# A change to a kernel

A Trainium2 kernel in Tile. Each change is traced through the code before it is run; then its result is given, and at the end why.

## The inputs

From the reference program:

~~~python
D_MODEL = 1024
BATCH = 1
SEQ = 1024
DEPTH = 1
GRID_W = 64
CTX_LEN = 256
N_MOD = 6
EPS = 1e-6
NEG_INF = -1e30
HEAD_DIM = 64
NA_WIDTH = D_MODEL // 2
NA_HEADS = NA_WIDTH // HEAD_DIM
LRU_WIDTH = D_MODEL // 4
LRU_HEADS = 4
LRU_BLOCK = LRU_WIDTH // LRU_HEADS
SC_WIDTH = D_MODEL - NA_WIDTH - LRU_WIDTH
COL_Q = 0
COL_K = COL_Q + NA_WIDTH
COL_V = COL_K + NA_WIDTH
COL_RX = COL_V + NA_WIDTH
COL_RG = COL_RX + LRU_WIDTH
COL_SB = COL_RG + LRU_WIDTH
COL_SC = COL_SB + SC_WIDTH
COL_SX = COL_SC + SC_WIDTH
IN_WIDTH = COL_SX + SC_WIDTH
LRU_CONV = 4
LRU_CONV_LEFT = 2
RG_C = 8.0
SC_CONV = 3
SC_CONV_LEFT = 1
WIN_R = 8
WIN_C = 16
Q_COLS = 16
K_COLS = 32
N_EXPERTS = 16
N_GROUPS = 4
E_PER_GROUP = N_EXPERTS // N_GROUPS
TOP_K = 2
D_EXPERT = 512
kernel_name = 'hybrid_na_rglru_shortconv_moe_dit'
~~~

The reference program's inputs, by name, type and shape:

~~~text
x: float32 [1, 1024, 1024]
c: float32 [1, 1024]
ctx: float32 [1, 256, 1024]
c_ctx: float32 [1024]
w_ada: float32 [1, 1024, 6144]
b_ada: float32 [1, 6144]
norm_mix_g: float32 [1, 1024]
w_in: float32 [1, 1024, 2816]
lru_conv_w: float32 [1, 4, 256]
lru_conv_b: float32 [1, 256]
rg_w: float32 [1, 2, 2, 4, 64, 64]
rg_b: float32 [1, 2, 2, 256]
rg_lam: float32 [1, 2, 256]
na_rpb: float32 [1, 8, 15, 31]
sc_conv_w: float32 [1, 3, 256]
sc_conv_b: float32 [1, 256]
mix_out_g: float32 [1, 1024]
w_out: float32 [1, 1024, 1024]
norm_ffn_g: float32 [1, 1024]
w_router: float32 [1024, 16]
b_router: float32 [16]
w_gate: float32 [1, 16, 1024, 512]
w_up: float32 [1, 16, 1024, 512]
w_down: float32 [1, 16, 512, 1024]
final_g: float32 [1024]
~~~

## The kernel

This version passes the check below. Parts that the changes do not touch are left out, as marked.

~~~python
from contextlib import ExitStack
import numpy as np
import concourse.bass as bass
import concourse.tile as tile
from concourse import mybir
F32 = mybir.dt.float32
F32R = mybir.dt.float32r
I32 = mybir.dt.int32
U32 = mybir.dt.uint32
AF = mybir.ActivationFunctionType
ALU = mybir.AluOpType
AX = mybir.AxisListType
PSUM = bass.MemoryType.PSUM
DRAM = bass.MemoryType.DRAM
P = 128
D = 1024
KD = D // P
T = 1024
C = 256
TA = T + C
TL = T + 2 * P
NE = 16
# ... lines 23 to 35 left out
def rev(ap):
    dims = [list(d) for d in ap.ap]
# ... lines 38 to 46 left out
class Kernel:
    def __init__(self, tc, a, dbg=None):
        self.tc, self.nc, self.a, self.dbg = tc, tc.nc, a, dbg or {}
        self.V, self.S, self.G, self.E = self.nc.vector, self.nc.scalar, self.nc.gpsimd, self.nc.tensor
# ... lines 51 to 55 left out
    def load(self, out, in_, eng=None):
        return (eng or self.nc.sync).dma_start(out=out, in_=in_)
# ... lines 58 to 64 left out
    def rsqrt_mean(self, ms, n):
        self.V.tensor_scalar(ms, ms, 1.0 / n, EPS, op0=ALU.mult, op1=ALU.add)
        self.G.tensor_tensor(out=ms, in0=ms, in1=self.half[:, 0:1].to_broadcast(list(ms.shape)), op=ALU.pow)
    def run(self):
        tc, nc, a, V = self.tc, self.nc, self.a, self.V
        with ExitStack() as es:
            const = es.enter_context(self.pool("const", bufs=1))
            dram = es.enter_context(self.pool("dram", space=DRAM, bufs=1))
            vec = const.tile([P, P], F32, name="vec")
            V.memset(vec, 0.0)
            self.load(vec[0:V_N, :], a["vecs"])
            cst = self.cst = const.tile([P, C_N], F32, name="cst")
            self.load(cst, a["cst"])
            self.vec = vec
# ... lines 79 to 82 left out
            self.vt = const.tile([P, P], F32, name="vt")
# ... lines 84 to 86 left out
            self.over, self.done, self.order, self.cnts = (const.tile([1, n], I32, name=c) for c, n in (
                ("over", NE), ("done", NE), ("order", NE), ("cnts", 7)))
# ... lines 89 to 92 left out
            self.mod_d = dram.tile([4, D], F32, name="mod_d")
            self.acc_d = dram.tile([T + P, D], F32, name="acc_d")
            self.h2_d = dram.tile([T, D], F32, name="h2_d")
            self.list_d = dram.tile([NE * TL, 2], I32, name="list_d")
# ... lines 97 to 117 left out
    def start(self):
        a, V, S, G, E = self.a, self.V, self.S, self.G, self.E
        ident, vt, sil = self.ident, self.vt, self.sil
        self.win, self.ws, self.acc = {}, {}, {}
        with self.pool("xp", side="right") as xp:
# ... lines 123 to 142 left out
            E.transpose(pv[:, 0:P], self.vec, ident)
            V.tensor_copy(vt, pv[:, 0:P])
            sg = self.lc
            S.activation(sg, vt[:, 0:16], AF.Exp, scale=-1.0)
            V.tensor_scalar_add(sg, sg, 1.0)
            V.reciprocal(sg, sg)
            V.tensor_mul(sil, vt[:, 0:16], sg)
# ... lines 150 to 162 left out
            def weigh(j):
# ... lines 164 to 168 left out
                for w, k0 in ((1, KA + KG), (0, 0)):
                    V.tensor_scalar_mul(mc[w], wk(k0), sv(w, k0))
                    for k in range(k0 + 1, KV):
                        V.scalar_tensor_tensor(out=mc[w], in0=wk(k), scalar=sv(w, k), in1=mc[w], op0=ALU.mult, op1=ALU.add)
                for k in range(KA, KA + KG):
                    G.tensor_scalar_mul(mt[0][:, 0], wk(k), sv(1, k))
                    G.tensor_add(out=mc[1], in0=mc[1], in1=mt[0][:, 0])
                for k in range(KA):
                    G.tensor_add(out=mc[1], in0=mc[1], in1=mt[1][:, k])
# ... lines 178 to 187 left out
            def mods(j, pm):
                md = xp.tile([P, 2, 2], F32, name="md", bufs=2)
                V.tensor_tensor(out=md, in0=pm, in1=vt[:, V_BA + j:V_BA + 16:8, None].to_broadcast([P, 2, 2]), op=ALU.add)
                am = xp.tile([P, 2], F32, name="am", bufs=3)
                V.tensor_scalar(am, md[:, 1, :], 1.0, vt[:, V_GM + j:V_GM + j + 1], op0=ALU.add, op1=ALU.mult)
# ... lines 193 to 221 left out
            self.split_w(0, G)
# ... lines 223 to 227 left out
            self.split_w(1, G)
# ... lines 229 to 265 left out
    def steps(self, i, g, k0, k1):
# ... lines 267 to 271 left out
        for k in range(k0, k1):
            r = self.hc[k] if g == 2 else self.h[k][:, :, o:o + n]
            for q, (l, m) in enumerate(((whi, 0), (whi, 1), (wlo, 0))):
                self.E.matmul(ps[:, 0:n], l[:, k, :], r[:, m, :], start=(k == 0 and q == 0), stop=(k == KD - 1 and q == 2))
        return o, n, ps[:, 0:n]
    def lru_consts(self):
        a, V, S, G, vt, lc = self.a, self.V, self.S, self.G, self.vt, self.lc
        z, u, s, q = (lc[:, 4 * i:4 * i + 4] for i in range(4))
        V.tensor_scalar_mul(z, vt[:, V_LAM:V_LAM + 4], -1.0)
        V.scalar_tensor_tensor(out=u, in0=z, scalar=-1.0, in1=z, op0=ALU.mult, op1=ALU.min)
# ... lines 282 to 292 left out
        V.scalar_tensor_tensor(out=q, in0=q, scalar=2.0, in1=z, op0=ALU.mult, op1=ALU.add)
        V.tensor_scalar_mul(lc[:, 0:4], q, 4.0)
        V.tensor_scalar_mul(lc[:, 4:8], q, -4.0)
        V.tensor_scalar_mul(self.hb, vt[:, V_RB:V_RB + 8], 0.5)
        gw = self.gw = self.vp.tile([P, 8, P], F32, name="gw", bufs=1)
        G.memset(gw, 0.0)
# ... lines 299 to 301 left out
    def inproj(self, hc_es):
        a, V, S, G, E = self.a, self.V, self.S, self.G, self.E
        vt, lc, hb, ones, ident = self.vt, self.lc, self.hb, self.ones, self.ident
# ... lines 305 to 310 left out
        def pump(*queues):
            for tasks in queues:
                for t in list(tasks):
                    if next(t, 0) == 0:
# ... lines 315 to 318 left out
        def conv(ch, rx):
            xc = free.pop(0)
            xcs[ch] = xc
            V.tensor_scalar(xc[:, 0:LW], rx[:, 0:LW], vt[:, V_CW + ch:V_CW + ch + 1], vt[:, V_CB + ch:V_CB + ch + 1],
                            op0=ALU.mult, op1=ALU.add)
            for k in range(1, 4):
                w = vt[:, V_CW + 2 * k + ch:V_CW + 2 * k + ch + 1]
                V.scalar_tensor_tensor(out=xc[:, 0:LW], in0=rx[:, k:k + LW], scalar=w, in1=xc[:, 0:LW], op0=ALU.mult, op1=ALU.add)
            free.append(rx)
        def lru(ch, d):
# ... lines 329 to 331 left out
            bufs = [free.pop(0) for _ in range(4)]
# ... lines 333 to 343 left out
            V.scalar_tensor_tensor(out=ti, in0=ti, scalar=1.0, in1=xc[:, 0:n], op0=ALU.add, op1=ALU.mult)
            yield 1
            S.activation(tr, av, AF.Square)
            V.scalar_tensor_tensor(out=th, in0=tr, scalar=1.0, in1=th, op0=ALU.add, op1=ALU.mult)
# ... lines 348 to 351 left out
            V.tensor_tensor_scan(out=r(tr[:, 1026:1282]), data0=r(av[:, 1026:1282]), data1=r(ti[:, 1026:1282]), initial=0.0,
                                 op0=ALU.mult, op1=ALU.add)
            h0 = tr[:, 1026:1027] if d else tr[:, 1281:1282]
            V.tensor_tensor_scan(out=r(th[:, 0:T]), data0=r(av[:, 0:T]), data1=r(ti[:, 0:T]), initial=h0,
                                 op0=ALU.mult, op1=ALU.add)
            yield 1
            if d:
                y = ylru[ch]
                G.tensor_add(out=y[:, 0:T], in0=y[:, 0:T], in1=th[:, 0:T])
# ... lines 361 to 365 left out
        def lrus():
            for _ in range(1):
# ... lines 368 to 371 left out
        def gelu(ch, x):
# ... lines 373 to 377 left out
            V.tensor_scalar(w, w, 0.044715, 1.0, op0=ALU.mult, op1=ALU.add)
            G.tensor_mul(out=w, in0=w, in1=xv)
            yield 1
            S.activation(w, w, AF.Tanh, scale=GELU_C)
            V.scalar_tensor_tensor(out=w, in0=w, scalar=1.0, in1=xv, op0=ALU.add, op1=ALU.mult)
# ... lines 383 to 386 left out
        def norm(ys, base):
            while len(free) < 4 or (base == 0 and not all(gelu_done)):
                yield 1
            sq = [free.pop(0) for _ in ys]
            for ch in range(2):
                S.activation(sq[ch][:, 0:T], ys[ch][:, 0:T], AF.Square)
            G.tensor_add(out=sq[0][:, 0:T], in0=sq[0][:, 0:T], in1=sq[1][:, 0:T])
# ... lines 394 to 399 left out
            V.tensor_scalar(rc, pn, 1.0 / 256, EPS, op0=ALU.mult, op1=ALU.add)
            G.tensor_tensor(out=rc, in0=rc, in1=self.half[:, 0:1].to_broadcast([P, 8]), op=ALU.pow)
            yield 1
            hl = [[sq[ch], free.pop(0)] for ch in range(2)]
            for hh in range(2):
                pr = self.psu.tile([P, 512], F32, name="ps")
                for t in range(4):
                    E.matmul(pr[:, t * P:(t + 1) * P], rc[:, hh * 4 + t:hh * 4 + t + 1].to_broadcast([P, P]), ident,
                             start=True, stop=True)
                for ch in range(2):
                    y = ys[ch][:, hh * 512:hh * 512 + 512]
                    V.scalar_tensor_tensor(out=y, in0=y, scalar=vt[:, V_MG + base + ch:V_MG + base + ch + 1],
# ... lines 412 to 425 left out
        def mod_rows():
# ... lines 427 to 436 left out
            for p in range(4):
                acc = self.mo.tile([P, D], F32, name="macc")
                row = self.mo.tile([1, D], F32, name="mrow")
                self.load(row, a["b_row"][:, (p + 2) * D:(p + 3) * D])
                for k in range(KD):
# ... lines 442 to 445 left out
                    else:
                        V.scalar_tensor_tensor(out=acc, in0=wa, scalar=self.sil[:, k:k + 1], in1=acc, op0=ALU.mult, op1=ALU.add)
# ... lines 448 to 452 left out
                G.tensor_sub(out=lo, in0=acc, in1=hi.bitcast(F32))
                yield 1
                for hh in range(2):
                    cs = slice(hh * 512, hh * 512 + 512)
                    pr = self.psu.tile([P, 512], F32, name="ps")
                    for i, x in enumerate((hi, lo)):
                        E.matmul(pr[0:1, :], one, x[:, cs], start=(i == 0), stop=(i == 1))
                    V.tensor_add(row[:, cs], pr[0:1, :], row[:, cs])
                self.load(self.mod_d[p:p + 1, :], row)
                yield 1
        def bias_table():
            for ty, s in enumerate((15, 7, -1)):
# ... lines 465 to 488 left out
        rxs = [free.pop(0) for _ in range(2)]
# ... lines 490 to 509 left out
        for ch in range(2):
# ... lines 511 to 517 left out
            V.tensor_scalar(y[:, 0:T], p[:, 0:T], vt[:, V_SW + ch:V_SW + ch + 1], vt[:, V_SB + ch:V_SB + ch + 1],
                            op0=ALU.mult, op1=ALU.add)
            for k in range(1, 3):
                w = vt[:, V_SW + 2 * k + ch:V_SW + 2 * k + ch + 1]
                V.scalar_tensor_tensor(out=y[:, 0:T], in0=p[:, k:k + T], scalar=w, in1=y[:, 0:T], op0=ALU.mult, op1=ALU.add)
# ... lines 523 to 525 left out
        gx = [free.pop(0) for _ in range(2)]
        side.append(norm(ysc, 2))
        for ch in range(2):
            x = gx[ch]
            block(8 + ch, lambda g, o, n, ps: S.copy(x[:, o:o + n], ps))
            side.append(gelu(ch, x))
        side.append(norm(ylru, 0))
        def ev_v(ch):
            pend = []
            def transposes():
                o, n, vT = pend.pop()
                pt = self.pst.tile([P, 512], F32, name="pt")
                for i in range(n // P):
                    E.transpose(pt[:, i * P:(i + 1) * P], vT[:, i * P:(i + 1) * P], ident)
                nb = n // P
                vo = vos[0][:, 0:T].bitcast(F32R).rearrange("p (b j d) -> p b j d", j=2, d=64)
                vos.append(vos.pop(0))
                pv = pt[:, 0:n].rearrange("p (b d) -> p b d", d=64)
                S.copy(vo[:, 0:2 * nb, 0, :], pv)
                V.tensor_sub(vo[:, 0:2 * nb, 1, :], pv, vo[:, 0:2 * nb, 0, :].bitcast(F32))
                self.load(self.v_d[o:o + n, 2 * ch:2 * ch + 2].rearrange("(b p) h j d -> p b (h j d)", p=P),
                          vo[:, 0:2 * nb].rearrange("p (b h) j d -> p b (h j d)", h=2).bitcast(F32))
            def ev(g, o, n, ps):
                if pend:
                    transposes()
                vT = self.vp.tile([P, 512], F32, name="vT", bufs=2)
                S.copy(vT[:, 0:n], ps)
                pend.append((o, n, vT))
            return ev, transposes
        flush = None
        vos = [free.pop(0) for _ in range(3)]
        for ch in range(4):
            ev, fl = ev_v(ch)
            def evac(g, o, n, ps):
                nonlocal flush
                if g == 0 and flush:
                    flush()
                    flush = None
                ev(g, o, n, ps)
            block(10 + ch, evac)
            flush = fl
        flush()
# ... lines 568 to 573 stand in the diff
        for ch in range(4):
            def ev(g, o, n, ps):
                for b in range(2):
                    h, r, q = 2 * ch + b, slice(64 * b, 64 * b + 64), slice(64 - 64 * b, 128 - 64 * b)
                    kx = self.kxc[h // 4][:, h % 4] if g == 2 else self.kx[h][:, o:o + n]
                    S.copy(kx[r], ps[r])
                    V.tensor_sub(kx[q], ps[r], kx[r].bitcast(F32))
            block(14 + ch, ev)
        drain(late)
        hc_es.close()
        qp = self.kq_es.enter_context(self.pool("qp", side="right", bufs=1))
        qs = [lambda dt, i=i: qp.tile([P, D], dt, name=f"q{i}") for i in range(16)]
        self.qs = [[qs[8 * j + i](F32R) for i in range(8)] for j in range(2)]
        self.kq = ks[:8] + qs[8:15] + qs[:8] + qs[15:] + ks[8:]
        self.ep = self.ep_es.enter_context(self.pool("ep", side="right", bufs=1))
        self.masks, self.bts = {}, []
        self.bias_tile(self.ep)
        self.mask(0)
        self.bias(0)
        for ch in range(4):
            def ev(g, o, n, ps):
                for b in range(2):
                    qh, ql = (x[2 * ch + b] for x in self.qs)
                    r = slice(64 * b, 64 * b + 64)
                    hv = tiled(qh[r], g)
                    S.copy(hv, grid(ps[r]))
                    V.tensor_sub(tiled(ql[r], g), grid(ps[r]), hv.bitcast(F32))
            block(18 + ch, ev)
            for b in range(2):
                r, q = slice(64 * b, 64 * b + 64), slice(64 - 64 * b, 128 - 64 * b)
                for x in self.qs:
                    x = x[2 * ch + b].bitcast(F32)
                    self.load(x[q], x[r])
    def bias_tile(self, pool):
        bt = pool.tile([P, 2, D], F32, name=f"bt{len(self.bts)}")
        self.G.memset(bt[:, :, 384:640], 0.0)
        self.bts.append(bt)
    def mask(self, n):
        self.masks[n] = self.ep.tile([P, 2, 384], F32, name="mask")
        for g in range(2):
            self.load(self.masks[n][:, g], self.a["mask"][3 * g + TY[n]])
    def bias(self, p):
        n, h, bt = p // 4, 2 * (p % 4), self.bts[p % 2]
        for g in range(2):
            o = (128, 0)[g]
            v = bass.AP(tensor=bt.tensor, offset=bt[:, g, 0:1].offset, ap=[list(bt.ap[0]), [640, 2], [1, 384]])
            self.load(v, self.b_d[h:h + 2, TY[n], :, o:o + 384].rearrange("h p k -> p h k"))
            self.G.tensor_add(out=v, in0=v, in1=self.masks[n][:, g:g + 1].to_broadcast([P, 2, 384]))
    def attention(self):
        a, V, S, G, E = self.a, self.V, self.S, self.G, self.E
        ident = self.ident
        ii = self.cst[:, C_II:C_II + 64]
        self.bp_es, self.ps_es = ExitStack(), ExitStack()
        bp = self.bp_es.enter_context(self.pool("bp", bufs=1))
        self.block = lambda i, dt: bp.tile([P, D], dt, name=f"block{i}")
        self.blocks = [None] * 8
        self.bias_tile(self.ep_es.enter_context(self.pool("ep2", side="right", bufs=1)))
        self.bias(1)
# ... lines 632 to 637 stand in the diff
            def windows(n):
                vws[n] = []
                for u in range(4):
                    t = self.block(4 * (n % 2) + u, F32R)
                    for i in range(4):
                        r = (4 * u + i) * 64 + KS[n]
                        self.load(t[32 * i:32 * i + 32].bitcast(F32), self.v_d[r:r + 32].rearrange("c h j d -> c (h j d)"))
                    vws[n].append(t.rearrange("p (h d) -> p h d", d=P))
            def scores(u, g):
                n, h = divmod(u, 8)
                it = 2 * n + g
                ps = pss.tile([P, 1024], F32, name="ps")
                lo, cx, all_ = ((slice(128, 512), slice(512, 768), slice(128, 768)),
                                (slice(512, 896), slice(256, 512), slice(256, 896)))[h % 2]
                kt = self.kx[h].rearrange("p (r c) -> p r c", c=64)[:, 4 * g:4 * g + 12, KS[n]:KS[n] + 32]
                for dst, kv in ((lo, kt), (cx, self.kxc[h // 4][:, h % 4])):
                    for i in range(2):
                        E.matmul(ps[:, dst], self.qs[i][h][:, it * P:(it + 1) * P], kv, start=(i == 0), stop=(i == 1))
                sm = sms[u, g] = ap.tile([P, 640], F32, name="sm", bufs=3)
                mx = ap.tile([P, 1], F32, name="mx", bufs=4)
                b0 = (0, 384)[h % 2]
                V.tensor_tensor_reduce(out=sm, in0=ps[:, all_], in1=self.bts[(u // 2) % 2][:, g, b0:b0 + 640], op0=ALU.add,
                                       op1=ALU.min, scale=-1.0, scalar=3.0e38, accum_out=mx)
                return mx
            def expo(u, g, mx):
                n, h = divmod(u, 8)
                if h == 0 and g == 0:
                    lss[n] = ap.tile([P, 2, 8], F32, name="ls")
                S.activation(sms[u, g], sms[u, g], AF.Exp, scale=-1.0, bias=mx, accum_out=lss[n][:, g, h:h + 1])
            def turn(u, g):
                if g == 0:
                    phs[u] = [ap.tile([P, 2, 5, P], F32R, name=f"p{j}") for j in range(2)]
                pt = pss.tile([P, 1024], F32, name="ps")[:, 0:640]
                o = 0 if u % 2 == 0 else 256
                sm = sms.pop((u, g))
                for b in range(5):
                    c = (o + b * P) % 640
                    E.transpose(pt[:, b * P:(b + 1) * P], sm[:, c:c + P], ident)
                ph, pl = (t[:, g].rearrange("p b q -> p (b q)") for t in phs[u])
                S.copy(ph, pt)
                return lambda: V.tensor_sub(pl, pt, ph.bitcast(F32))
            def values(u, part):
# ... lines 680 to 688 left out
                for q, (pp, m, w, b0, b1) in enumerate(jobs):
# ... lines 690 to 695 left out
                    else:
                        x = pp[:, 0, b0]
                        mv = bass.AP(tensor=x.tensor, offset=x.offset, ap=[list(x.ap[0]), [(5 + b1 - b0) * P, 2], [1, P]])
# ... lines 699 to 703 left out
            def back(u):
                n, h = divmod(u, 8)
                if h % 4 == 0:
                    pys[n] = psy.tile([P, 2, 4, 64], F32, name="py")
# ... lines 708 to 711 left out
                if h % 4 == 3:
# ... lines 713 to 715 left out
                    V.tensor_tensor(out=ys[n].rearrange("p g (h d) -> p g h d", d=64)[:, :, hs], in0=pys[n],
                                    in1=ls[:, :, hs, None].to_broadcast([P, 2, 4, 64]), op=ALU.mult)
            nms = {}
            def norm(n, g):
# ... lines 720 to 722 left out
                S.activation(ap.tile([P, 640], F32, name="sm", bufs=3)[:, 0:512], y, AF.Square, accum_out=ms)
# ... lines 724 to 727 left out
            def norm3(n, g):
                y = ys[n][:, g]
                yn = self.block(4, F32R) if n == 3 and g else ap.tile([P, D], F32R, name="yn", bufs=1)
                yn = [yn[:, j * 512:j * 512 + 512].rearrange("p (b q) -> p b q", q=P) for j in range(2)]
                pt = pss.tile([P, 1024], F32, name="ps")
                for b in range(4):
                    E.transpose(pt[:, b * P:(b + 1) * P], y[:, b * P:(b + 1) * P], ident)
                yv = [t.rearrange("p b q -> p (b q)") for t in yn]
                self.split(yv[0], yv[1], pt[:, 0:512])
                c = (2 * n + g) * P
                for j in range(2):
                    self.load(self.y_d[j][0:512, c:c + P].rearrange("(b p) q -> p b q", p=P), yn[j].bitcast(F32))
            self.load(vc.bitcast(F32), self.v_d[T:TA].rearrange("(b p) h j d -> p b h (j d)", p=P))
            windows(0)
            self.load(grow, a["mg"][:, 0:512].to_broadcast([P, 512]))
            last = 32
            for g in range(2):
                expo(0, g, scores(0, g))
            for u in range(last + 2):
                n, h = divmod(u, 8)
                if h == 4 and n < 3:
                    self.mask(n + 1)
                    windows(n + 1)
                if h % 2 == 1 and (u + 3) // 2 < 16:
                    self.bias((u + 3) // 2)
                for g in range(2):
                    mx = scores(u + 1, g) if u + 1 < last else None
                    sub = turn(u, g) if u < last else None
                    if mx is not None and g == 0:
                        expo(u + 1, g, mx)
                    if 1 <= u <= last:
                        values(u - 1, g)
                        if g:
                            copy_y(u - 1)
                    if mx is not None and g:
                        expo(u + 1, g, mx)
                    if sub:
                        sub()
                    if g == 0 and u >= 2:
                        back(u - 2)
                    if n > 0:
                        step = {(2, 0): (norm, 0), (2, 1): (norm, 1), (3, 0): (norm2, 0), (3, 1): (norm3, 0),
                                (4, 0): (norm2, 1), (4, 1): (norm3, 1)}.get((h, g))
                        if step:
                            step[0](n - 1, step[1])
                self.wout_step(u)
            for g in range(2):
                norm(3, g)
# ... lines 776 to 792 stand in the diff
                self.load(self.blocks[k], a["w_out"][k * P:(k + 1) * P, :])
        if u >= 26:
            k = u - 26
            hi, lo, raw = self.kq[k](F32R), self.kq[15 + k](F32R), self.blocks[k % 4]
            if k % 2 or k == 6:
                self.split(hi, lo, raw)
            else:
                self.G.tensor_copy(hi, raw)
                self.G.tensor_sub(lo, raw, hi.bitcast(F32))
            if k < 4:
                self.load(raw, a["w_out"][(k + 4) * P:(k + 5) * P, :])
            self.whi.append(hi)
            self.wlo.append(lo)
        if u == 30:
            self.mix_load(0, [self.kq[i] for i in (8, 9, 10)])
        if u == 31:
            self.ep_es.close()
# ... lines 810 to 837 stand in the diff
    def mix_load(self, it, bufs=None):
        if it < 8:
            sl = slice(it * P, (it + 1) * P)
            if bufs is None:
                bufs = [lambda dt, c=c: self.op.tile([P, D], dt, name=c, bufs=1) for c in ("ys0", "ys1", "xt")] if it % 2 \
                    else self.kq[23:]
            ys, xt = [f(F32R) for f in bufs[:2]], bufs[2](F32)
            ys = [y.rearrange("p (k q) -> p k q", q=P) for y in ys]
            for j in range(2):
                self.load(ys[j].bitcast(F32), self.y_d[j][:, sl].rearrange("(k p) q -> p k q", p=P))
            self.load(xt, natural(self.a["x"], it))
            self.ins[it] = ys, xt
    def wout(self, it, halves=(0, 1), k0=0, k1=KD):
        ys = self.ins[it][0]
        for hh in halves:
            cs = slice(hh * 512, hh * 512 + 512)
            if k0 == 0:
                self.po[hh] = self.ps[0].tile([P, D], F32, name="ps")[:, 0:512]
            for k in range(k0, k1):
                for i, (y, w) in enumerate(((0, self.whi), (0, self.wlo), (1, self.whi))):
                    self.E.matmul(self.po[hh], ys[y][:, k, :], w[k][:, cs],
                                  start=(k == 0 and i == 0), stop=(k == KD - 1 and i == 2))
    def residual(self, it):
        V, G, xt, po, row = self.V, self.G, self.ins[it][1], self.po, self.rows[0]
        x1 = self.x1 = self.kq[11](F32) if it == 0 else self.block(9, F32) if it == 1 else self.op.tile([P, D], F32, name="x1")
        for hh in range(2):
            cs = slice(hh * 512, hh * 512 + 512)
            V.tensor_tensor(out=x1[:, cs], in0=po[hh], in1=row[:, cs], op=ALU.mult)
            yield
            V.tensor_add(out=x1[:, cs], in0=x1[:, cs], in1=xt[:, cs])
            if hh:
                self.show("x1", x1, slice(it * P, (it + 1) * P))
            yield
    def mixout(self):
        tc, nc, a, V, S, G, E = self.tc, self.nc, self.a, self.V, self.S, self.G, self.E
        cst, ident, ones, rows = self.cst, self.ident, self.ones, self.rows
        list_d = self.list_d
        pss, psv, psy = self.ps
        op = self.op = self.op_es.enter_context(self.pool("op2", side="right"))
        bp = self.bp_es.enter_context(self.pool("bp2", bufs=1))
        first8 = self.block
        self.block = lambda i, dt: bp.tile([P, D], dt, name=f"block{i}") if i > 7 else first8(i, dt)
# ... lines 880 to 882 left out
        osum = op.tile([P, NE], F32, name="osum", bufs=4)
# ... lines 884 to 886 left out
        first = Weights(self, 0)
        self.queue, self.ws = [first], [first]
        pc = psv.tile([P, NE], F32, name="pv")
        E.matmul(pc, ones, self.sws, start=True, stop=True)
        V.tensor_add(self.br, self.br, pc)
        x1s, xTs, h2s, mss, routed, hots = {0: self.x1}, {}, {}, {}, {}, {}
        def norm(it, residual=()):
            h2 = h2s[it] = op.tile([P, D], F32, name="h2")
            ms = op.tile([P, 2], F32, name="ms", bufs=3)
            for hh in range(2):
                cs = slice(hh * 512, hh * 512 + 512)
                if residual:
                    for _ in range(2):
                        next(residual)
# ... lines 901 to 909 left out
            for hh in range(2):
                cs = slice(hh * 512, hh * 512 + 512)
                V.scalar_tensor_tensor(out=h2[:, cs], in0=x1[:, cs], scalar=ms, in1=rows[2][:, cs], op0=ALU.mult, op1=ALU.mult)
                yield
                (V if it == 7 else G).tensor_add(out=h2[:, cs], in0=h2[:, cs], in1=rows[1][:, cs])
                yield
        def after(n, task):
            for _ in range(n):
                yield
            yield from task
        def together(*tasks):
            tasks = list(tasks)
            while tasks:
                for t in list(tasks):
                    if next(t, 0) == 0:
                        tasks.remove(t)
# ... lines 926 to 932 left out
        def logits(xT):
            pl = psv.tile([P, NE], F32, name="pv")
            for k in range(KD):
                E.matmul(pl, xT[:, k, :], self.wr[:, k, :], start=(k == 0), stop=(k == KD - 1))
            return pl
        def route(it, pl):
            q = op.tile([P, 12, NE], F32, name="q", bufs=3)
# ... lines 940 to 948 left out
            V.tensor_tensor_reduce(out=lg, in0=lg, in1=self.br, op0=ALU.add, op1=ALU.min, scale=-1.0, scalar=3.0e38, accum_out=c[:, 0:1])
# ... lines 950 to 957 left out
            for i, a0, a1 in ((0, pg[:, :, 0::2], pg[:, :, 1::2]), (2, pg[:, :, 0:2], pg[:, :, 2:4]), (4, pg[:, :, 0:2], rev(pg[:, :, 2:4]))):
                V.tensor_tensor(out=s6[:, :, i:i + 2], in0=a0, in1=a1, op=ALU.add)
                yield
            V.tensor_reduce(out=sc[:, 0:4], in_=s6, axis=AX.X, op=ALU.max)
# ... lines 962 to 966 left out
            V.tensor_scalar(t1, cst[:, C_GRP:C_GRP + 16], ix[:, 0, 0:1], -0.5, op0=ALU.is_equal, op1=ALU.add)
# ... lines 968 to 974 left out
            for j, oh in enumerate((oh1, oh2)):
                V.tensor_scalar(oh, cst[:, C_I16:C_I16 + 16], ix[:, 1, j:j + 1], None, op0=ALU.is_equal)
                yield
            V.tensor_tensor(out=oo, in0=oh1, in1=oh2, op=ALU.add)
            yield
            on = op.tile([P, NE], F32, name="osum", bufs=4)
            V.tensor_tensor(out=on, in0=state["osum"], in1=oo, op=ALU.add)
            yield
            V.tensor_tensor(out=c[:, 7:8], in0=w8[:, 0:1], in1=w8[:, 1:2], op=ALU.add)
# ... lines 984 to 986 left out
            rec = op.tile([P, 2, 2], I32, name="rec", bufs=3)
            V.tensor_copy(rec[:, :, 0], self.tok[:, it:it + 1].to_broadcast([P, 2]))
# ... lines 989 to 993 left out
        def rank(it):
            q, c, rec, before = routed.pop(it)
            oo, rk = q[:, 6, :], q[:, 7, :]
            pk = psy.tile([P, NE], F32, name="py")
            E.matmul(pk, cst[:, C_TRI:C_TRI + P], oo, start=True, stop=False)
            E.matmul(pk, ones, before, start=False, stop=True)
            for _ in range(8):
                yield
            V.tensor_tensor(out=rk, in0=pk, in1=cst[:, C_E:C_E + 16], op=ALU.add)
# ... lines 1003 to 1007 left out
            for j in range(2):
                oh = q[:, 4 + j, :]
                V.tensor_tensor_reduce(out=oh, in0=oh, in1=rk, op0=ALU.mult, op1=ALU.add, scale=1.0, scalar=0.0, accum_out=c[:, 8 + j:9 + j])
                yield
                si = op.tile([P, 1], I32, name=f"si{j}")
                G.tensor_copy(si, c[:, 8 + j:9 + j])
                st = nc.gpsimd.indirect_dma_start(
                    out=list_d, out_offset=bass.IndirectOffsetOnAxis(ap=si[:, 0:1], axis=0),
                    in_=rec[:, j, :], in_offset=None)
                for x in scat:
                    tc.declare_no_dep(st.ins, x.ins, reason="slots are unique")
                scat.append(st)
        together(norm(0))
        self.mix_load(2)
        for it in range(1, 8):
            if it == 3:
                self.los, self.his = ([self.kq[i](F32R) for i in c] for c in ((8, 9, 10), (11, 12, 13)))
                self.xgs = [self.block(9, F32), self.blocks[10], self.kq[14](F32)]
                for x in self.xgs:
                    G.memset(x, 0.0)
            if it > 1:
                self.load(natural(self.acc_d[0:T], it - 1), self.x1)
            self.load(natural(self.h2_d, it - 1), h2s[it - 1])
            self.fetches(1)
            if it == 1:
                xTs[0] = op.tile([P, KD, P], F32, name="xT")
            self.wout(it, (0,), 0, 5)
            turn(x1s.pop(it - 1), xTs[it - 1], (0, 1) if it == 1 else (1,))
            self.wout(it, (0,), 5)
            own = norm(it, self.residual(it))
            for _ in range(2):
                next(own)
            xT = xTs[it] = op.tile([P, KD, P], F32, name="xT")
            together(route(it - 1, logits(xTs.pop(it - 1))))
            if it < 7:
                self.wout(it, (1,), 0, 4)
                next(own)
                turn(x1s[it], xT, (0,))
                self.wout(it, (1,), 4)
                together(own, rank(it - 1))
                self.mix_load(it + 2)
                if it > 3:
# ... lines 1050 to 1081 stand in the diff
                E.matmul(xp[:, k * P:(k + 1) * P], x[:, k * P:(k + 1) * P], m,
                         start=(first and k % 4 == 0), stop=(last and k % 4 == 3))
        pick(self.xgs[0], ident, True)
        pick(h2s[6], hots[6])
        together(route(7, pl))
        self.load(natural(self.acc_d[0:T], 7), self.x1)
        self.load(natural(self.h2_d, 7), h2s[7])
        r7 = rank(7)
# ... lines 1090 to 1097 stand in the diff
        V.tensor_copy(cn, pc[0:1, :])
        V.tensor_copy(self.cnts[:, 0:2], cn[:, 0:2])
        self.show("cnt", cn)
        self.op_es.close()
        self.show("list", list_d.bitcast(F32))
        self.show("h2", self.h2_d)
    def fetches(self, n=99, eng=None):
        while n and self.queue and self.raws:
            w = self.queue[0]
            raw = self.raws.pop(0)
            self.load(raw, self.a["w_moe"][w.e, w.next], eng)
            w.raw.append(raw)
            w.next += 1
            n -= 1
            if w.next == 12:
                self.queue.pop(0)
    def places(self, buf):
        V, cst, cn, N = self.V, self.cst, self.cn, NE - 2
        dn, key, rk = (buf[0:1, 16 * i:16 * i + n] for i, n in enumerate((NE, N, N)))
        g1, g2 = (buf[0:1, i:i + N * N].rearrange("o (p e) -> o p e", e=N) for i in (256, 512))
        fix = lambda c: cst[0:1, c:c + N]
        inner, outer = (lambda x: x[:, None, :].to_broadcast([1, N, N])), (lambda x: x[:, :, None].to_broadcast([1, N, N]))
        V.scalar_tensor_tensor(out=key, in0=cn[:, 2:], scalar=16.0, in1=fix(C_TIE), op0=ALU.mult, op1=ALU.add)
        V.tensor_tensor(out=g1, in0=inner(key), in1=outer(key), op=ALU.is_gt)
        V.tensor_reduce(out=rk, in_=g1, axis=AX.X, op=ALU.add)
        V.tensor_tensor(out=g1, in0=inner(rk), in1=outer(fix(C_POS)), op=ALU.is_equal)
        for dst, x, c in ((self.order[:, 2:], fix(C_I16 + 2), 0), (self.cnts[:, 2:6], cn[:, 2:], ASK - 2)):
            V.tensor_tensor(out=g2, in0=g1, in1=inner(x), op=ALU.mult)
            V.tensor_reduce(out=key, in_=g2, axis=AX.X, op=ALU.add)
            V.tensor_copy(dst, key[:, c:c + dst.shape[1]])
        V.tensor_tensor(out=g2, in0=g1, in1=outer(fix(C_CAP)), op=ALU.mult)
        V.tensor_reduce(out=key, in_=g2.rearrange("o p e -> o e p"), axis=AX.X, op=ALU.add)
        V.memset(dn, 2.0 * P)
        V.tensor_copy(dn[:, 2:], key)
        V.tensor_copy(self.done, dn)
        V.scalar_tensor_tensor(out=dn, in0=dn, scalar=-1.0, in1=cn, op0=ALU.mult, op1=ALU.add)
        V.tensor_scalar_max(dn, dn, 0.0)
        V.tensor_copy(self.over, dn)
        V.tensor_reduce(out=rk[:, 0:1], in_=dn, axis=AX.X, op=ALU.max)
        V.tensor_copy(self.cnts[:, 6:], rk[:, 0:1])
    def gather(self, rec, xg, m=P, src=None):
        self.nc.gpsimd.indirect_dma_start(
            out=xg[0:m], out_offset=None, in_=self.h2_d if src is None else src,
            in_offset=bass.IndirectOffsetOnAxis(ap=rec[0:m, 0:1], axis=0), bounds_check=T - 1, oob_is_err=False)
    def experts(self):
        tc, nc, a, V, S, G, E = self.tc, self.nc, self.a, self.V, self.S, self.G, self.E
        ident, acc_d, list_d = self.ident, self.acc_d, self.list_d
        gather = self.gather
        with self.pool("me", side="right", bufs=1) as me, ExitStack() as pes:
            xgs = self.xgs
# ... lines 1148 to 1152 left out
            recs = me.tile([P, NE, 2, 2], I32, name="recs")
# ... lines 1154 to 1167 left out
            ws[0].preps(12)
# ... lines 1169 to 1172 left out
            def scatter(rec, y, m=P):
                nc.gpsimd.indirect_dma_start(
                    out=acc_d, out_offset=bass.IndirectOffsetOnAxis(ap=rec[0:m, 0:1], axis=0),
                    in_=y[0:m], in_offset=None, compute_op=ALU.add)
# ... lines 1177 to 1193 left out
            def silu(t, g, u):
                S.activation(t, g, AF.Tanh, scale=0.5)
                V.scalar_tensor_tensor(out=t, in0=t, scalar=1.0, in1=g, op0=ALU.add, op1=ALU.mult)
                V.tensor_mul(t, t, u)
            class Tile:
# ... lines 1199 to 1201 left out
                def gate_up(self, half, k0=0, k1=KD):
                    if k0 == 0:
                        self.pg[half] = psg.tile([P, 512], F32, name=f"{self.name}{half}")
                    for k in range(k0, k1):
                        for i, (x, m) in enumerate(TERMS):
# ... lines 1207 to 1218 left out
                def down(self, c, half):
                    if half == 0 and c == 0:
                        self.py = [psy.tile([P, 512], F32, name="py") for _ in range(2)]
                    for f in (2 * half, 2 * half + 1):
                        for i, (x, m) in enumerate(TERMS):
# ... lines 1224 to 1231 left out
            class Half(Tile):
                def pair(self, ps, x, hi, lo, first, last):
                    E.matmul(ps[0:HALF] if not first else ps, x[:, 0:HALF] if not first else x, lo if not first else hi,
                             start=first, stop=False)
                    E.matmul(ps if not first else ps[0:HALF], x if not first else x[:, 0:HALF], hi if not first else lo,
# ... lines 1237 to 1259 left out
                def down(self, c, half):
                    if half == 0 and c == 0:
                        self.py = [psy.tile([P, 512], F32, name="py") for _ in range(2)]
# ... lines 1263 to 1286 left out
            lv = list_d.rearrange("(e j p) c -> e p j c", p=P, j=TL // P)
            expert = {0: 0, 1: 1}
            def look(i):
                if i < NE:
                    if i >= 2:
                        expert[i] = nc.values_load(self.order[0:1, i:i + 1], engines=(mybir.EngineType.SP,),
                                                   min_val=0, max_val=NE - 1)
# ... lines 1294 to 1296 left out
            def second(i):
                return xgs[1 + i % 2]
            def rows(i):
                return HALF if KINDS[i] == "H" or KINDS[i] == "I" and (i == 1 or i > 1 and RANKS[i - 2] < 7) else 0
            def ahead(i):
                if rows(i):
                    gather(rec(i, 1), second(i), rows(i))
            def later(i, n, w):
                with tc.If(n <= P + HALF) as small:
                    if not rows(i):
                        gather(rec(i, 1), second(i), HALF)
                        turn_half(second(i))
                    run(Half(rec(i, 1), None, w, "ph"))
                with small.Else():
                    gather(rec(i, 1), second(i))
                    run(Tile(rec(i, 1), turn(second(i), 1), w, "ph"))
            def overflow():
                w2 = xgs[2], yt
                xT, hT = xgs[1].rearrange("p (k t) -> p k t", t=P), ut.rearrange("p (k t) -> p k t", t=P)
                with tc.For_i(0, NE) as e:
                    n = nc.values_load(self.over[0:1, bass.ds(e, 1)], min_val=0, max_val=T - P)
                    with tc.If(n > 0):
                        o = nc.values_load(self.done[0:1, bass.ds(e, 1)], min_val=P, max_val=2 * P)
                        with tc.For_i(0, n, P) as j:
                            r = me.tile([P, 2], I32, name="rec")
                            self.load(r, list_d[bass.ds(e * TL + o + j, P), :])
                            gather(r, xgs[0])
                            for hh in range(2):
                                pt = pst.tile([P, 512], F32, name="pt")
                                for i in range(4):
                                    E.transpose(pt[:, i * P:(i + 1) * P], xgs[0][:, (hh * 4 + i) * P:(hh * 4 + i + 1) * P], ident)
# ... lines 1328 to 1341 left out
                            py = [psy.tile([P, 512], F32, name="py") for _ in range(2)]
# ... lines 1343 to 1347 left out
                            for c in range(2):
                                cs = slice(c * 512, c * 512 + 512)
                                V.scalar_tensor_tensor(out=xgs[0][:, cs], in0=py[c], scalar=r[:, 1:2].bitcast(F32),
                                                       in1=row5[:, cs], op0=ALU.mult, op1=ALU.mult)
                            scatter(r, xgs[0])
            look(0)
            look(1)
            self.load(row5, self.mod_d[3:4, :].to_broadcast([P, D]), S)
            gather(rec(1, 0), xgs[0])
# ... lines 1357 to 1369 left out
            for i in range(NE - 1):
# ... lines 1371 to 1400 left out
                if i:
                    x0 = turn(xgs[0], 0)
                    gather(rec(i + 2, 0), xgs[0]) if i + 2 < NE else None
# ... lines 1404 to 1423 left out
                else:
# ... lines 1425 to 1430 left out
                    if i and rows(i + 1):
                        turn_half(second(i + 1))
                    if not i:
                        x0 = turn(xgs[0], 0)
                        gather(rec(i + 2, 0), xgs[0])
# ... lines 1436 to 1442 left out
            w = ws[NE - 1]
# ... lines 1444 to 1447 left out
            i, accs = NE - 1, []
            scr, ms = ut, self.sil[:, 0:12]
            def acc(m):
                for _ in range(m):
# ... lines 1452 to 1475 left out
            def put(t, x):
                nc.gpsimd.indirect_dma_start(
                    out=out, out_offset=bass.IndirectOffsetOnAxis(ap=t.rec[:, 0:1], axis=0),
                    in_=x, in_offset=None, bounds_check=T - 1, oob_is_err=False)
            gather(rec(i, 1), second(i))
            t = Tile(rec(i, 0), x0, w, "pg")
            w.preps(12)
            fg = self.raws.pop(0)
            self.load(fg, a["final_g"].to_broadcast([P, D]))
# ... lines 1485 to 1489 left out
            gather(rec(i, 0), xgs[0], P, acc_d)
# ... lines 1491 to 1494 left out
            gather(rec(i, 1), xgs[1], P, acc_d)
# ... lines 1496 to 1505 left out
            last(t, xgs[0], 0, 8)
            last(t, xgs[0], 1, 8)
# ... lines 1508 to 1518 left out
            last(s, xgs[1], 0, 10)
# ... lines 1520 to 1522 left out
            put(t, xgs[0])
            last(s, xgs[1], 1, 10)
            put(s, xgs[1])
class Weights:
    def __init__(self, k, e):
        self.k, self.e, self.raw, self.parts, self.next, self.freed = k, e, [], [], 0, 0
# ... lines 1529 to 1536 left out
    def preps(self, n, eng=None):
        while len(self.parts) < n:
            self.split(eng)
# ... lines 1540 to 1551 left out
def _layout(i):
# ... lines 1553 to 1569 left out
    tok = np.arange(T, dtype=np.int32).reshape(2, 8, 4, 16).transpose(1, 3, 2, 0).reshape(P, 8)
    linit = np.zeros((NE * TL, 2), np.int32)
    linit[:, 0] = T + np.arange(NE * TL) % P
# ... lines 1573 to 1577 left out
    for g in range(2):
        for ty, n in enumerate((0, 1, 3)):
            ok = row_ok[8 * g:8 * g + 8, None, 4 * g:4 * g + 12, None] & col_ok[None, 16 * n:16 * n + 16, None, KS[n]:KS[n] + 32]
            mask[g, ty] = np.where(ok, 0.0, NEG)
    w_gu = np.concatenate([f["w_gate"][0], f["w_up"][0]], axis=2).reshape(NE, 8, P, D)
    w_moe = np.concatenate([w_gu, f["w_down"][0].reshape(NE, 4, P, D)], axis=1)
    return {
        "x": f["x"][0], "ctx": f["ctx"][0], "vecs": vecs, "w_ada": f["w_ada"][0], "b_row": f["b_ada"], "w_in": f["w_in"][0],
        "rg_w": f["rg_w"][0], "rpb": rpb, "mask": mask.reshape(6, P, 384), "w_out": f["w_out"][0],
        "mg": f["mix_out_g"], "gf": f["norm_ffn_g"], "w_router": f["w_router"], "b_router": f["b_router"].reshape(1, NE),
        "w_moe": w_moe, "final_g": f["final_g"].reshape(1, D),
        "cst": cst, "tok": tok, "linit": linit, "slot": np.arange(P, dtype=np.float32)[None],
    }
def kernel(**inputs):
# ... lines 1592 to 1599 left out
    for i, (shape, dtype) in enumerate(_OUTS):
# ... lines 1601 to 1606 left out
~~~

## The check

Each version is built for the chip and then run in the instruction-level simulator with its race detector on. The run must end, and the outputs must be finite and agree with the reference within bounds. A version can fail by a data race, a semaphore race, a deadlock, NaN or inf, wrong values, a read of memory that it has not written, or a refusal by the build. The simulator fills memory that was never written with NaN and refuses most reads of bytes that still belong to an earlier tile. Tile gives a tile its slot at its first write; tiles of one tag take their slots in the order in which the code first writes them, while other ready work may be reordered; a deadlock over slots is found when the kernel is built.

## Change 1, to the kernel above

~~~diff
--- before.py
+++ after.py
@@ -568,6 +568,9 @@
         drain(side)
         gp_es.close()
         kp = self.kq_es.enter_context(self.pool("kp", side="right", bufs=1))
+        self.wr = self.vec.rearrange("p (k e) -> p k e", e=NE)
+        self.cols = vt[:, 0:24].rearrange("p (j k) -> p j k", j=3)
+        self.br, self.sws, self.tok = vt[:, 24:40], vt[:, 40:56], vt[:, 56:64].bitcast(I32)
         ks = [lambda dt, i=i: kp.tile([P, D], dt, name=f"k{i}") for i in range(10)]
         self.kx = [ks[i](F32R) for i in range(8)]
         self.kxc = [ks[8 + i](F32R).rearrange("p (h c) -> p h c", c=C) for i in range(2)]
@@ -632,6 +635,7 @@
         pss, psv, psy = self.ps = [self.ps_es.enter_context(self.pool(c, space=PSUM, bufs=n))
                                    for c, n in (("pss", 3), ("psv", 1), ("psy", 1))]
         with self.pool("ap") as ap:
+            self.ap = ap
             grow = ap.tile([P, 512], F32, name="grow", bufs=1)
             vc = ap.tile([P, 2, 8, P], F32R, name="vc", bufs=1)
             vws, ys, lss, pys, phs, sms, pts, pvs, yTs = ({} for _ in range(9))
@@ -776,17 +780,24 @@
             self.wout(0)
             for g in range(2):
                 norm2(3, g)
+            for g in range(2):
+                norm3(3, g)
             for _ in self.residual(0):
                 pass
             self.load(natural(self.acc_d[0:T], 0), self.x1)
-            for g in range(2):
-                norm3(3, g)
+            V.scalar_tensor_tensor(out=self.rows[2], in0=self.rows[2], scalar=1.0, in1=self.gf, op0=ALU.add, op1=ALU.mult)
     def wout_step(self, u):
         a = self.a
         if u == 16:
             self.load(self.acc_d[T:T + P, :], a["x"][0:P, :])
             self.load(natural(self.h2_d, 7), natural(a["x"], 7))
             self.whi, self.wlo, self.ins, self.po = [], [], {}, {}
+            self.load(self.wr, a["w_router"].rearrange("(k p) e -> p k e", p=P))
+            self.load(self.br, a["b_router"].to_broadcast([P, NE]))
+            for j, row in enumerate((self.mod_d[1], self.mod_d[2], a["gf"][0])):
+                self.load(self.cols[:, j], row.rearrange("(k p) -> p k", p=P))
+            self.load(self.tok, a["tok"])
+            self.load(self.list_d, a["linit"])
         if u == 25:
             self.blocks[:4] = [self.block(i, F32) for i in range(4)]
             for k in range(4):
@@ -810,28 +821,17 @@
             self.op_es = ExitStack()
             op = self.op = self.op_es.enter_context(self.pool("op", side="right", bufs=1))
             self.rows = [op.tile([P, D], F32, name=f"row{r}") for r in range(3)]
-            self.wr = op.tile([P, KD, NE], F32, name="wr")
-            self.br = op.tile([P, NE], F32, name="br")
-            self.tok = op.tile([P, 8], I32, name="tok")
             self.gf = self.kq[11](F32)
             for r, t in enumerate(self.rows):
                 self.load(t, self.mod_d[r:r + 1, :].to_broadcast([P, D]))
             self.load(self.gf, a["gf"].to_broadcast([P, D]))
             self.mix_load(1, [self.kq[i] for i in (12, 13, 14)])
-            self.load(self.wr, a["w_router"].rearrange("(k p) e -> p k e", p=P))
-            self.load(self.br, a["b_router"].to_broadcast([P, NE]))
-            cols = self.cols = op.tile([P, 3, KD], F32, name="cols")
-            for j, row in enumerate((self.mod_d[1], self.mod_d[2], a["gf"][0])):
-                self.load(cols[:, j], row.rearrange("(k p) -> p k", p=P))
-            self.load(self.tok, a["tok"])
             self.slot = op.tile([P, P], F32, name="slot")
             self.load(self.slot, a["slot"].to_broadcast([P, P]))
-            self.load(self.list_d, a["linit"])
-        if u == 33:
+        if u == 24:
             V, cols, wr = self.V, self.cols, self.wr
-            V.scalar_tensor_tensor(out=self.rows[2], in0=self.rows[2], scalar=1.0, in1=self.gf, op0=ALU.add, op1=ALU.mult)
+            sw = self.ap.tile([P, 640], F32, name="sm", bufs=3)[:, 0:P].rearrange("p (k e) -> p k e", e=NE)
             V.scalar_tensor_tensor(out=cols[:, 1], in0=cols[:, 1], scalar=1.0, in1=cols[:, 2], op0=ALU.add, op1=ALU.mult)
-            sw, self.sws = (self.op.tile(list(n), F32, name=c) for c, n in (("sw", (P, KD, NE)), ("sws", (P, NE))))
             V.tensor_tensor(out=sw, in0=wr, in1=cols[:, 0, :, None].to_broadcast([P, KD, NE]), op=ALU.mult)
             V.tensor_reduce(out=self.sws, in_=sw.rearrange("p k e -> p e k"), axis=AX.X, op=ALU.add)
             V.tensor_tensor(out=wr, in0=wr, in1=cols[:, 1, :, None].to_broadcast([P, KD, NE]), op=ALU.mult)
@@ -1050,32 +1050,26 @@
                     first.preps(it - 3)
         early = op.tile([P, 2], I32, name="early", bufs=1)
         self.load(early, list_d[0:P])
-        self.gather(early, self.xgs[0])
         self.queue.append(Weights(self, 1))
         self.ws.append(self.queue[-1])
         for k in range(0, KD, 2):
             self.wout(it, (1,), k, k + 2)
             self.his += self.whi[k:k + 2]
             self.los += self.wlo[k:k + 2]
-            if k == 0:
-                first.preps(4, V)
             if k == 2:
                 next(own)
                 turn(x1s[7], xT, (0,))
-                first.preps(5, V)
         r6 = rank(6)
         next(r6)
-        for _ in range(3):
+        for _ in range(5):
             next(own)
         turn(x1s[7], xT, (1,))
+        self.gather(early, self.xgs[0])
+        first.preps(4, V)
         pl = logits(xT)
         for _ in range(10):
             next(r6)
-        next(own)
-        next(own)
-        first.preps(7, G)
         together(own)
-        together(r6)
         xp = self.xp = pss.tile([P, D], F32, name="ps")
         def pick(x, m, first=False, last=False):
             for k in range(KD):
@@ -1090,8 +1084,8 @@
         for _ in range(11):
             next(r7)
         pick(h2s[7], hots[7], False, True)
-        together(r7)
-        first.preps(10, V)
+        together(r6, r7)
+        first.preps(7, V)
         pc = psy.tile([P, NE], F32, name="py")
         E.matmul(pc, ones, state["osum"], start=True, stop=True)
         cn = self.cn = self.lc[0:1, 0:NE]
~~~

### Trace

1. The hunks, in order.
- inproj: `self.wr` becomes a view of `vec`. `self.cols`, `self.br`, `self.sws` and `self.tok` become views of `vt`, columns 0:24, 24:40, 40:56 and 56:64.
- attention: `self.ap = ap` keeps the pool handle.
- attention tail: both `norm3(3, g)` move ahead of `residual(0)`. The `rows[2]` update that reads `self.gf` moves from u == 33 to after `residual(0)` and the store of x1.
- wout_step: the loads of wr, br, cols, tok and list_d move from u == 31 to u == 16. The router weight arithmetic moves from u == 33 to u == 24, with scratch `sw` under tag `sm`. The op tiles wr, br, tok, cols, sw and sws go.
- mixout tail: `self.gather(early, ...)` moves later, preps go from 4, 5, 7, 10 to 4, 7, `own` is advanced 5 instead of 3 + 2, and `together(r6)` joins `together(r6, r7)`.

2. Shapes of the aliases. `vec` is [128, 128] F32 and KD * NE = 8 * 16 = 128, so wr is [128, 8, 16]. The vt ranges are 3 * 8 = 24, then 16, 16 and 8 columns, ending at 64, disjoint and within 128. The tok view is I32 over 4-byte words, and `a["tok"]` is int32 [128, 8]. All fit.

3. Does anything still need the old contents of `vec` or `vt`? `vec` is read by `E.transpose(pv[:, 0:P], self.vec, ident)` in start. `vt` is read in start, lru_consts, conv, norm and the short convolution, all issued before attention. The first overwrite is at u == 16 inside attention, after `drain(side)` and `drain(late)`. It goes to the same tile object, so the write-after-read order is tracked. The printed attention, mixout and experts lines use neither tile under its old meaning; `self.lc` and `self.sil` are separate names. Omitted lines are not judged.

4. Who writes the new views before their first read? At u == 16: wr from w_router, br from b_router, cols from `mod_d[1]`, `mod_d[2]` and gf, then tok, then list_d. The mod_d rows are stored by mod_rows in inproj, and the DRAM tile carries that dependency. At u == 24 `cols[:, 1]` is rewritten, `sw = wr * cols[:, 0]`, sws is reduced from sw, and wr is scaled last. sws is first written there, under its view, and first read by `E.matmul(pc, ones, self.sws, ...)` in mixout. `self.rows` and `self.gf` do not occur in the u == 24 block, so their creation at u == 31 is no name error. All operands are SBUF F32 on Vector.

5. Slots of tag `sm`, three buffers. Trip u = 24: `scores(25, 0)` enters, `turn(24, 0)` pops (24,0), `scores(25, 1)` enters and `turn(24, 1)` pops (24,1). At the end (25,0) and (25,1) live, so `sw` takes the third slot. At u = 25 `scores(26, 0)` needs a slot. It waits for the release of sw, whose last reader is the tensor_reduce on Vector, issued earlier and dependent on nothing in trip 25. Attention's own `norm` scratch is at h = 2 and 3, not in trip 24. No cycle forms. The slice uses 128 of 640 columns, written in full before the read.

6. PSUM at the attention tail. pss has three slots of two banks, with psv and psy one bank each: 8 banks. `self.wout(0)` holds two pss slots through `po[0]` and `po[1]` until residual. Each `norm3` needs one pss tile. The g = 0 tile takes the third slot and g = 1 waits for its split to finish. Neither split needs residual, so both complete. The po values are only read later and stay intact.

7. The moved gf read. `self.gf = self.kq[11](F32)`, and `residual(0)` makes x1 with `self.kq[11](F32)`. Index 11 of kq falls in `qs[8:15]`, so both have tag q11 in a pool of one buffer. Earlier the gf read preceded x1; now it is issued after x1's first write. Is that a slot deadlock? x1's first write needs the release of gf, which needs the `rows[2]` update. That update reads rows[2] and gf, both DMA-loaded at u == 31, and writes rows[2]. Residual reads `rows[0]`, po and xt, so the update depends on nothing derived from x1. Other ready work may be reordered, so the update can be placed ahead of x1's first write. The order of first writes in the tag stays gf, then x1. There is no data cycle. gf's bytes survive because its release counts every accessor. The case rests on that reordering and is the riskiest point.

8. rows[2] is next read in mixout's `norm`, after the update in program order. The value is the same (1 + row) * gf.

9. list_d initialisation at u == 16 precedes every scatter in mixout. Only scatters are declared free of dependencies among themselves (`for x in scat`), so the ordering of the initialising load against them is kept.

10. The gather. `early` is still loaded at its old place, before rank(6) scatters, so it holds the same records. The gather into xgs[0] is still issued before `pick(self.xgs[0], ident, True)`. The rows named come from earlier tiles whose h2_d stores were issued. Unused records name rows T and up and are skipped by `bounds_check=T - 1`, with xgs zeroed by memset.

11. Generator counts. own after its first two: 1 + 3 + 2 before, 1 + 5 now, so no exhaustion, and half 1 of x1s[7] is at least as complete at `turn(..., (1,))`. r6: 1 + 10 = 11 nexts before `pick(h2s[6], hots[6])`. r7 also takes 11 before `pick(h2s[7], hots[7])`, so hots[6] exists on the same count.

12. r6's tail now comes after route(7). The buffers of c stand in omitted lines. r6's tail would depend on nothing from route(7) in any case. pk of rank 6 in the single psy slot is read by the rk add, inside the 11 nexts, before pk of rank 7. The si tiles alternate r6, r7, each written and consumed before the next. The later `early` reader precedes both, and the final list reads come after both tails.

13. Preps. `preps(n)` loops until n parts exist, and `ws[0].preps(12)` in experts finishes the set. At preps(4) his and los have gained all eight whi and wlo tiles after their last wout reads, so targets exist. The body of split is omitted. Fewer early splits only delay the freeing of raw buffers, and `fetches` stops when raws is empty.

14. Weighing. Aliases, scratch slot, PSUM and generator counts all close. The riskiest access is gf's read after x1 reuses tag q11, closed by the independence of the `rows[2]` line from x1. The remaining doubt is how the build orders that slot. The forecast is a pass.

Verdict before the run: it passes the check (chance of passing: 72 in 100).

### Result

The version deadlocked.

~~~text
DeadlockException: Deadlock detected!
Tile q11_5116 (needed by I-5117, InstTensorTensor from kernel.py::865) is waiting for a slot of tag 'q11' (without tag= or offset=, a tile's tag is its name) of pool 'qp' (bufs=1); all of that tag's slots are held by q11_4992.
If the tiles on a line above must be live at the same time, raise bufs= for their tag or give some of them another tag.
  line 1597, in kernel: with tile.TileContext(nc) as tc:
~~~

## Trying a fix

Tile q11_5116 is `x1` of `residual(0)`, made by `self.kq[11](F32)` and first written by I-5117, the `V.tensor_tensor` at 865. Its tag has bufs=1. The holder q11_4992 is very likely `self.gf`, the q11 tile made just before, at u == 31. Change 1 moved the `rows[2]` line, the last reader of `gf`, behind `residual(0)`. So `x1` waits for a release that counts a Vector read issued later, and the build did not carry that read past the wait. Step 7 named this pair but rested on the reordering. A repair must issue the last read of `gf` before the first write of `x1`. Directly before the residual loop suffices and keeps the line after `wout(0)` and both `norm3` calls. At the other moved scratch, `sw`, the last read already precedes the next `sm` tile.

~~~diff
--- before.py
+++ after.py
@@ -783,8 +783,8 @@
             for g in range(2):
                 norm3(3, g)
+            V.scalar_tensor_tensor(out=self.rows[2], in0=self.rows[2], scalar=1.0, in1=self.gf, op0=ALU.add, op1=ALU.mult)
             for _ in self.residual(0):
                 pass
             self.load(natural(self.acc_d[0:T], 0), self.x1)
-            V.scalar_tensor_tensor(out=self.rows[2], in0=self.rows[2], scalar=1.0, in1=self.gf, op0=ALU.add, op1=ALU.mult)
     def wout_step(self, u):
         a = self.a
~~~

Every access of `gf` now precedes the first write of `x1`, so tag q11 can pass on without any reordering. The update needs only the loads of `rows[2]` and `gf`, and `residual(0)` reads `rows[0]`, so no new dependency or tile arises. What remains is a second fault hidden by the deadlock: the later gather into `xgs[0]`, the joined rank tails, or preps, where the body of split is left out. Their printed slot and generator counts close, so a pass is likely. Chance of passing: 86 in 100.

The patched version passed the check.

The run confirms that issuing the last read of `gf` before the first write of `x1` clears the deadlock, and that no second fault stops the check; the patched version was not run on a chip. The patch cures the fault. It gives up only having the `rows[2]` line behind `residual(0)` and the store of `x1`. The line could also stand before `self.wout(0)`, which is untried with the rest of change 1. Moving the read is not the only kind of repair, as "must" in the try has it: the message also names more `bufs=` for the tag or another tag, and both are untried.

## Why change 1 failed

The deciding rule is one of order on one engine: where an engine issues its instructions in the order in which the code has them, none may need a slot that only a later one on the same engine frees. With a single buffer, the next tile's first write waits until every accessor of the earlier tile is done, so, unless the build moves it ahead, the earlier tile's last reader has to stand in the code before that write. That other ready work may be reordered does not promise that a later reader on the same engine passes a write that waits for a slot. The rule comes from the message and the code, and the passing run bears it out.

Before the change the read of `self.gf` stood in the u == 33 block, ahead of `residual(0)`, so the slot could pass to `x1` without any reordering.

On a chip. The build stops while the instructions are being ordered, so no program exists and nothing reaches a chip.

The trace in hindsight. Step 7 went wrong. It asked about a slot deadlock and closed the question with "the update can be placed ahead of x1's first write". That freedom was assumed; it was right that no data cycle exists, but the slot needs none. Step 14 repeated the assumption.

Step 5 places the scratch of attention's `norm` at h = 2 and 3. The printed dictionary calls `norm` at h = 2 alone, for both g; at h = 3 it calls `norm2`, whose body is left out, and `norm3`, which takes no `sm` tile. Trip 24 has h = 0, so the finding does not turn on this.

Step 5's finding that `sw` makes no cycle agrees with the last run, since the patched version keeps `sw` under tag `sm` and passes. The trace named no second fault, and none showed.

To carry over. When a read of a tile moves, list the tiles of its tag. Keep the old tile's last access in the code before the first write of the tile that needs its slot, which in a one-buffer tag is the next tile. Do not count on the build to move that access ahead, even if no data links the two.
